# A change to a kernel

A Trainium2 kernel in raw Bass. Each change is traced through the code before it is run; then its result is given, and at the end why.

## The inputs

From the reference program:

~~~python
D_MODEL = 1024
BATCH = 1
SEQ = 256
DEPTH = 2
N_MIXERS = 2
N_DIFF_LAYERS = (DEPTH + 1) // 2
N_SWA_LAYERS = DEPTH // 2
DIFF_HEADS = 8
DIFF_HEAD_DIM = D_MODEL // DIFF_HEADS // 2
DIFF_Q_BLOCK = 128
SWA_Q_HEADS = 16
SWA_KV_HEADS = 4
SWA_GROUP = SWA_Q_HEADS // SWA_KV_HEADS
SWA_HEAD_DIM = D_MODEL // SWA_Q_HEADS
WINDOW = 128
SWA_BLOCK = WINDOW
ROPE_DIM = 64
ROPE_THETA = 10000.0
D_FF = 2816
CONV_WIDTH = 3
PLE_DIM = 256
EPS = 1e-6
DEPTH_2 = 1
HEAD_DIM = 64
DIL_GROUPS = ((128, 1), (512, 4), (2048, 16))
DIL_HEADS_PER_GROUP = 4
N_DIL_HEADS = DIL_HEADS_PER_GROUP * len(DIL_GROUPS)
N_SB_HEADS = 8
DIL_WIDTH = N_DIL_HEADS * HEAD_DIM
DIL_OUT_WIDTH = DIL_HEADS_PER_GROUP * HEAD_DIM
SB_WIDTH = N_SB_HEADS * HEAD_DIM
D_FF_2 = 4 * D_MODEL
BLOCK = 128
RMS_EPS = 1e-6
NEG_INF = -1e30
IN_COLS = 3 * DIL_WIDTH + 3 * SB_WIDTH + 2 * D_MODEL
_drawn_inputs = setup_inputs
def setup_inputs(seed=0):
    out = dict(first_inputs(seed))
    for name, value in second_inputs(seed + 1).items():
        if name != "x":
            out[name + "_2"] = value
    return out
def setup_inputs(seed=0):
    import zlib
    import numpy as np
    out = dict(_drawn_inputs(seed))
    spreads = {}
    factors = {'ple_norm': 5.33,
     'swa_sinks': 8.0,
     'ffn_conv_b': 3.091,
     'norm_mix_g_2': 5.211,
     'b_gate_2': 8.0,
     'norm_mlp_g_2': 3.229,
     'norm_final_g_2': 2.871}
    for name, (base, spread) in spreads.items():
        noise = np.random.default_rng([zlib.crc32(name.encode()), seed]).standard_normal(out[name].shape)
        drawn = base * np.exp(spread * noise) if base else spread * noise
        out[name] = __import__('jax').numpy.asarray(drawn.astype(out[name].dtype))
    for name, factor in factors.items():
        out[name] = (out[name] * factor).astype(out[name].dtype)
    return out
~~~

## The kernel

This version passes the check below. Parts that the changes do not touch are left out, as marked.

~~~python
import math
from contextlib import ExitStack
import numpy as np
import concourse.bass as bass
from concourse import mybir
F32 = mybir.dt.float32
F32R = mybir.dt.float32r
BF16 = mybir.dt.bfloat16
I32 = mybir.dt.int32
ALU = mybir.AluOpType
ACT = mybir.ActivationFunctionType
AX = mybir.AxisListType
P = 128
SEQ = 256
T = SEQ // P
D = 1024
KD = D // P
HALF = 512
HD = 64
# ... lines 20 to 54 left out
C_ID = 0
# ... lines 56 to 74 left out
def three_layer_kernel(nc, x, p, positions, attn_norm, ffn_norm, ple_norm, final_norm, diff_w_qkv,
# ... lines 76 to 79 left out
    with ExitStack() as ctx:
        def sb(name, shape, dt=F32):
            return ctx.enter_context(nc.sbuf_tensor(name, shape, dt))
        def sem(name):
            return ctx.enter_context(nc.semaphore(name))
# ... lines 85 to 107 left out
        sinks = sb("sinks", [P, 16])
        stat = sb("stat", [P, 400])
        identb = sb("identb", [P, P], BF16)
        maskb = sb("maskb", [P, 2, P], BF16)
        zerob = sb("zerob", [P, P], BF16)
        scr = sb("scr", [P, 10368])
        ps = ctx.enter_context(nc.psum_tensor("ps", [P, 8, HALF], F32))
        ident = tab[:, C_ID:C_ID + P]
        xhi, xlo = xs[:, :, 0, :], xs[:, :, 1, :]
        def region(first, size, pattern=None, **kw):
            v = scr[:, first:first + size]
            return v.rearrange(pattern, **kw) if pattern else v
        ss = stat[:, 0:18]
        rstd = stat[:, 18:36]
        nhalf = stat[:, 36:44]
        nlam = stat[:, 44:45]
        subg = stat[:, 45:46]
        lam2 = stat[:, 46:48]
        posf = stat[:, 48:50]
# ... lines 127 to 137 stand in the diff
        nmax2 = stat[:, 338:346]
        esum2 = stat[:, 346:354]
        rsum2 = stat[:, 354:362]
        ssg = stat[:, 363:365]
        rboth = stat[:, 365:367]
        rtmp = stat[:, 367:369]
# ... lines 144 to 146 left out
        qS = region(0, 2048, "p (a c) -> p a c", c=SEQ)
        kT = region(2048, 2048, "p (a c) -> p a c", c=SEQ)
        vtm = region(4096, 2048, "p (t c) -> p t c", t=T)
        rotA = region(6144, 1024, "p (t c) -> p t c", t=T)
        rotB = region(7168, 1024, "p (t c) -> p t c", t=T)
        Eb = region(8192, 1024, "p (b j c) -> p b j c", b=2, j=2)
# ... lines 153 to 158 stand in the diff
        trg = region(4096, 4 * P, "p (a c) -> p a c", a=4)
        lamb = region(4608, 4 * HD, "p (a d) -> p a d", a=4)
        cgv = region(0, 2048, "p (b g c) -> p b g c", b=2, g=2)
        sgl = region(2048, 1024, "p (b c) -> p b c", b=2)
        hid = region(3072, 1024, "p (b c) -> p b c", b=2)
        usc = region(4096, 2048, "p (b g c) -> p b g c", b=2, g=2)
        ulow = region(7168, 1024, "p (g c) -> p g c", g=2)
        ga = pp[:, :, :].rearrange("p t (m c) -> p (t m) c", c=SEQ)
        gb = region(0, 2048, "p (m c) -> p m c", c=SEQ)
        mB = region(2048, 2048, "p (j c) -> p j c", c=HALF)
        qTa = region(2048, 1536, "p (a c) -> p a c", c=SEQ)
        kTa = region(3584, 1536, "p (a c) -> p a c", c=SEQ)
        va = region(5120, 1536, "p (t c) -> p t c", t=T)
        qTb = region(6656, 1024, "p (a c) -> p a c", c=SEQ)
        kTb = region(7680, 1024, "p (a c) -> p a c", c=SEQ)
        vb = region(8704, 1024, "p (t c) -> p t c", t=T)
# ... lines 175 to 177 left out
        sba = region(0, 1024)
        ETs = region(1024, 1024)
        dlL = region(6656, 3072, "p (b c) -> p b c", b=2)
        ETb = xn.rearrange("p t c -> p (t c)")[:, 0:1536]
        rel = region(0, 1536, "p (b c) -> p b c", b=3)
        rsq = region(1536, 1536, "p (b c) -> p b c", b=3)
        hg = pp
        gfin = region(6144, D)
        gmid = region(6144, D)
# ... lines 187 to 238 left out
        t_ready = sem("t_ready")
        t_free = sem("t_free")
        s_ready = sem("s_ready")
        max_ready = sem("max_ready")
        exp_ready = sem("exp_ready")
        mix_ready = sem("mix_ready")
# ... lines 245 to 250 stand in the diff
        swa_hi_ready = sem("swa_hi_ready")
        sinkexp_ready = sem("sinkexp_ready")
        orstd_ready = sem("orstd_ready")
        on_ready = sem("on_ready")
        sb_hi_ready = sem("sb_hi_ready")
# ... lines 256 to 287 left out
        def column(m, i):
            return slice(m, m + 1) if i is None else bass.ds(i * (2 * FFN_TURN) + m, 1)
# ... lines 290 to 295 left out
        IN2.append(("vb", 0, u, 2))
        u += 2
        for kind, cols in (("qb", 512), ("kb", 512)):
            for j in range(cols // 256):
                IN2.append((kind, j, u, 1))
                u += 1
        for kind in ("qa", "ka"):
            for j in range(3):
                IN2.append((kind, j, u, 1))
                u += 1
        IN2.append(("va0", 0, u, 2))
        IN2.append(("va1", 0, u + 2, 2))
        u += 3
        for j in range(8):
            IN2.append(("gl", j, u, 1))
# ... lines 311 to 313 left out
        for kind, j, u, nb in IN2:
# ... lines 315 to 318 left out
            in2_bank.append(banks[0])
            in2_need.append(max(last_use.get(b, 0) for b in banks))
            done += nb
            in2_count.append(done)
            for b in banks:
                last_use[b] = done
        in2_at = {f"{kind}{j}": n for n, (kind, j, _, _) in enumerate(IN2)}
# ... lines 326 to 328 left out
                      [[(6, 0), (6, SEQ), (3, 0)], [(7, 0), (7, SEQ), (3, SEQ)]]]
        BLOCKS = [(qt, i) for qt in range(2) for i in range(4)]
        N_A = 8
        SWA_BLOCKS = [(g, qt, r, 2 * ip) for g in range(2) for qt in range(2) for ip in range(2) for r in range(2)]
        T_ORDER = [f"0{name}{t}" for name in ("q0", "k0") for t in range(T)]
# ... lines 334 to 342 stand in the diff
            T_ORDER += [f"2D{s}{n}" for n in range(qt + 2)]
        T_USE = {name: n for n, name in enumerate(T_ORDER)}
        PP_BANK = ((0, 2), (2, 0))
        TB, OB = 4, 5
        S_AT = {"A": 0, "B": 8, "1": 16, "S": 32, "D": 40}
        with nc.Block() as block:
            @block.sync
            def _(sp):
# ... lines 351 to 353 left out
                def load_trig():
# ... lines 355 to 357 left out
                    sp.dma_start(sinks[:, :], swa_sinks[0].partition_broadcast(P)).then_inc(trig_loaded, 16)
# ... lines 359 to 468 left out
            def _(pool):
                steps = [0]
                def settle(ins):
                    steps[0] += 1
                    ins.then_inc(pool_step, 1)
                    pool.wait_ge(pool_step, steps[0])
# ... lines 475 to 477 left out
                def norm_rstd(n):
                    for t in range(T):
# ... lines 480 to 484 left out
                        if n in (1, 4):
                            pool.wait_ge(ident_loaded, 16)
                            pool.wait_ge(rstd_ready, c + 1)
                            pool.tensor_scalar(diag[:, t, :], ident, r, None, ALU.mult).then_inc(diag_ready, 1)
# ... lines 489 to 507 left out
                for t in range(T):
# ... lines 509 to 516 left out
                    pool.tensor_scalar(diag[:, t, :], ident, rboth[:, t:t + 1], None, ALU.mult).then_inc(diag_ready, 1)
# ... lines 518 to 535 left out
            def _(act):
# ... lines 537 to 544 left out
                def split_half(count=1):
                    for _ in range(count):
                        u, a = split[0], half[0]
                        cols = slice(a * UNIT // 2, (a + 1) * UNIT // 2)
                        if a == 0:
                            act.wait_ge(raw_full[u % RAW], 16 * (u // RAW + 1))
                            act.wait_ge(weights_used, u - RING + 1)
                        ins = act.activation(whi[:, u % RING, cols], raw[:, u % RAW, cols], ACT.Copy)
                        ins.then_inc(hi_ready if a else hi_half, 1)
                        split[0] += a
                        half[0] = 1 - a
# ... lines 556 to 566 left out
                def copy_T(dst, src, scale=1.0):
                    act.wait_ge(t_ready, tcount[0] + 1)
                    if scale == 1.0:
                        act.activation(dst, src, ACT.Copy).then_inc(t_free, 1)
                    else:
                        act.activation(dst, src, ACT.Copy, scale=scale).then_inc(t_free, 1)
                    tcount[0] += 1
# ... lines 574 to 580 left out
                def norm_hi(n, t, hf):
                    for b in (2 * hf, 2 * hf + 1):
                        act.wait_ge(xT_ready, KD * n + 4 * t + b + 1)
                        for k in (2 * b, 2 * b + 1):
                            g = GAIN[n] + k
                            act.activation(xhi[:, k, t * P:(t + 1) * P],
                                           ps[:, 4 + b, (k % 2) * SEQ + t * P:(k % 2) * SEQ + (t + 1) * P],
                                           ACT.Identity, scale=vecT[:, g:g + 1]).then_inc(xhi_ready, 1)
                def norm_sumsq(n, t):
# ... lines 590 to 594 left out
                    act.activation(xn[:, t, :], h[:, t, :], ACT.Square, accum_out=ss[:, c:c + 1]).then_inc(sumsq_ready, 1)
# ... lines 596 to 602 left out
                def rms_row(n):
                    act.wait_ge(rB_T, n + 1)
                    act.activation(rB[:, :], ps[:, (0, 0, 7)[n], 0:SEQ], ACT.Copy).then_inc(rB_ready, 1)
                    if n == 2:
                        act.activation(rBq[:, :], ps[:, 7, 0:SEQ], ACT.Copy, scale=0.125).then_inc(rB_ready, 1)
                def ple_proj(l, hf):
                    u = U0[f"pp{l}"]
                    if hf == 0:
                        act.wait_ge(tile0_done, TM[f"pp{l}"])
                    else:
                        act.wait_ge(weights_used, u + 1)
                    for t in range(T):
                        act.activation(pp[:, t, hf * HALF:(hf + 1) * HALF], ps[:, PP_BANK[l][hf] + t, :], ACT.Copy)\
                            .then_inc(pp_ready, 1)
# ... lines 617 to 621 left out
                def gate(l, after):
                    n = 3 + 3 * l
                    def bank(t, hf):
# ... lines 625 to 627 left out
                        act.activation(xn[:, t, hf * HALF:(hf + 1) * HALF], ps[:, 2 * t + hf, :], ACT.Sigmoid,
                                       scale=rstd[:, c:c + 1]).then_inc(gate_ready, 1)
# ... lines 630 to 692 left out
                def block_exp(b):
                    a = b % 2
                    act.wait_ge(max_ready, b - a + 2)
                    for j in range(2):
                        ins = act.activation(Eb[:, a, j, :], ps[:, 6 + j, a * SEQ:(a + 1) * SEQ], ACT.Exp,
                                             bias=nmax[:, b, j:j + 1], scale=1.0, accum_out=esum[:, b, j:j + 1])
                    ins.then_inc(exp_ready, 1)
                def o_copy0(st, s):
# ... lines 701 to 704 left out
                    act.activation(junk, ps[:, OB, 0:P], ACT.Square, scale=rsum[:, b, 0:1],
                                   accum_out=oss[:, st, qt, i:i + 1])
                    act.activation(xn[:, qt, c:c + P], ps[:, OB, 0:P], ACT.Identity, scale=rsum[:, b, 0:1])\
                        .then_inc(o_read, 1)
                first = raw[:, 0, :].rearrange("p (k n) -> p k n", k=4)
                act.dma_start(tab[:, 0:P], table[:, 0:P]).then_inc(ident_loaded, 16)
                act.dma_start(first[:, 0:2], rows(diff_w_qkv[0], 0, 2, 0, HALF)).then_inc(first_half, 16)
                act.dma_start(first[:, 2:4], rows(diff_w_qkv[0], 2, 2, 0, HALF)).then_inc(raw_full[0], 16)
# ... lines 713 to 735 left out
                act.activation(lam2, lam2, ACT.Exp).then_inc(lam_exps, 1)
# ... lines 737 to 741 left out
                def copy_qs(tiles, t):
                    copy_T(qS[:, tiles, t * P:(t + 1) * P], ps[:, TB, :].rearrange("p (a c) -> p a c", c=P), 0.125)
# ... lines 744 to 763 left out
                def o_hi(first, nt, count, qt, scaled):
# ... lines 765 to 767 left out
                    if scaled:
                        act.activation(dst, src, ACT.Identity, scale=subg).then_inc(ohi_ready, 1)
# ... lines 770 to 773 left out
                for s in range(0, N_A, 2):
                    more = s + 2 < N_A
# ... lines 776 to 796 left out
                split_half()
                v_copy(HALF, "qkv0.5", u + 11, 2)
                for s in range(0, N_A, 2):
                    more = s + 2 < N_A
                    at_copy0()
                    if more:
                        split_half()
                        block_exp(10 + s)
                    o_copy0(1, s)
                    if more:
# ... lines 807 to 812 left out
                    split_half()
                    if s in (0, 2):
                        ple_proj(0, s // 2)
# ... lines 816 to 829 left out
                preload(5, ACT.Exp)
                copy_k(slice(0, 2), 0)
                ahead(u + 2)
                copy_k(slice(0, 2), 1)
                ahead(u + 3)
                for t in range(T):
# ... lines 836 to 882 stand in the diff
                ahead(U0["wo1"] + 3)
                ffn(1)
                boundary(5)
                ahead(U0["ffn1"] + 32)
                ahead(U0["gate1"])
# ... lines 888 to 891 left out
                for t in range(T):
                    act.wait_ge(hg_ready, t + 1)
                    act.wait_ge(sumsq_ready, 13 + t)
                    act.activation(xn[:, t, :], hg[:, t, :], ACT.Square, accum_out=ssg[:, t:t + 1]).then_inc(sumsqg_ready, 1)
# ... lines 896 to 898 left out
                def sb_sigmoids(s):
                    pr, qt = SB_PAIRS[s]
                    nk = P * (qt + 1)
                    act.wait_ge(s_ready, S_AT["S"] + 2 * s + 2)
                    for buf, sign in ((sbm, -1.0), (sbp, 1.0)):
                        ins = act.activation(buf[:, 0:4 * nk].rearrange("p (j c) -> p j c", j=2), ps[:, 6:8, 0:2 * nk],
                                             ACT.Sigmoid, scale=sign)
                    ins.then_inc(sb_l, 1)
                def sb_copy(s, part):
                    copy_T(ETs[:, part * HALF:(part + 1) * HALF], ps[:, TB, :])
                def sb_hi(s):
                    pr, qt = SB_PAIRS[s]
                    act.wait_ge(o_ready, S_AT["S"] + 2 * s + 2)
                    act.activation(ohi[:, pr:pr + 2, qt * P:(qt + 1) * P], ps[:, OB, 0:2 * P].rearrange("p (a c) -> p a c", c=P),
                                   ACT.Copy).then_inc(sb_hi_ready, 1)
                def dil_exp(s):
                    pr, qt = DIL_PAIRS[s]
                    n = 3 * (qt + 1) * P
                    act.wait_ge(max_ready, MAX2 + s + 1)
                    for j in range(2):
                        v = dlL[:, s % 2, j * n:(j + 1) * n]
                        ins = act.activation(v, v, ACT.Exp, bias=nmax2[:, 2 * s + j:2 * s + j + 1], scale=1.0,
                                             accum_out=esum2[:, 2 * s + j:2 * s + j + 1])
                    ins.then_inc(exp_ready, 1)
# ... lines 923 to 925 left out
                def dil_hi(s):
                    pr, qt = DIL_PAIRS[s]
                    act.wait_ge(o_ready, S_AT["D"] + s + 1)
# ... lines 929 to 1013 left out
                def last_squares(t, c0, c1, n, parts):
                    act.wait_ge(h_ready, 4 * 7 + parts)
                    act.activation(xn[:, t, c0:c1], h[:, t, c0:c1], ACT.Square, accum_out=ssl[:, n:n + 1]).then_inc(sumsq_ready, 1)
                def last_half(t, c0, gains):
                    act.wait_ge(rstd_ready, 17 + t)
                    act.wait_ge(gained, gains)
                    act.activation(xn[:, t, c0:D], pp[:, t, c0:D], ACT.Copy, scale=rstd[:, 16 + t:17 + t]).then_inc(out_act, 1)
# ... lines 1021 to 1031 left out
            def _(dve):
                split = [0]
                steps = [0]
                def settle(ins):
                    steps[0] += 1
                    ins.then_inc(dve_step, 1)
                    dve.wait_ge(dve_step, steps[0])
# ... lines 1039 to 1043 left out
                def split_half(count=1):
                    for _ in range(count):
                        u, a = split[0], half[0]
                        cols = slice(a * UNIT // 2, (a + 1) * UNIT // 2)
                        if a:
                            dve.wait_ge(hi_ready, u + 1)
                        elif u == 0:
                            dve.wait_ge(first_cast, 1)
                        else:
                            halved[0] += 1
                            dve.wait_ge(hi_half, halved[0])
                        ins = dve.tensor_tensor(wlo[:, u % RING, cols], raw[:, u % RAW, cols], whi[:, u % RING, cols].bitcast(F32),
                                                ALU.subtract)
                        if a:
                            ins.then_inc(lo_ready, 1)
                        elif u < 2:
                            ins.then_inc(first_lo, 1)
                        split[0] += a
                        half[0] = 1 - a
# ... lines 1063 to 1083 left out
                def residual(name, u, t, hf):
                    res_done(name, u, t, hf)
                    v = h[:, t, hf * HALF:(hf + 1) * HALF]
                    dve.tensor_tensor(v, ps[:, 2 * t + hf, :], v, ALU.add).then_inc(h_ready, 1)
# ... lines 1088 to 1139 left out
                def rope_cos(c, t, name, u, bank, heads):
                    w = heads * HD
                    per_head, paired, wide = rope_views(name, heads)
                    tile_done(name, u, t)
                    if c:
                        dve.wait_ge(t_ready, ROPE_T[c - 1] + t + 1)
                    dve.tensor_tensor(paired(rotA[:, t, 0:w]), per_head(ps[:, bank + t, 0:w]), wide(cosr[:, t, :]), ALU.mult)
                def rope_sin(c, t, name, u, bank, heads):
                    w = heads * HD
                    per_head, paired, wide = rope_views(name, heads)
                    src = ps[:, bank + t, 0:w]
                    for hf in range(2):
                        a = hf * HD // 2
                        b = HD // 2 - a
                        ins = dve.tensor_tensor(paired(rotB[:, t, 0:w])[:, :, :, a:a + HD // 2],
                                                per_head(src)[:, :, :, b:b + HD // 2],
                                                wide(sinr[:, t, a:a + HD // 2]), ALU.mult)
                    if name == "qkv1.0":
                        ins = dve.tensor_scalar(vtm[:, t, 0:256], ps[:, bank + t, 256:512], rstd[:, 6 + t:7 + t], None, ALU.mult)
                    ins.then_inc(rope_read, 1)
                def rope_add(c, t, heads):
                    w = heads * HD
                    dve.wait_ge(rope_read, 2 * c + t + 1)
                    dve.tensor_tensor(rotA[:, t, 0:w], rotA[:, t, 0:w], rotB[:, t, 0:w], ALU.add).then_inc(rope_ready, 1)
                def rope_mul(c, t, name, u, bank, heads):
                    rope_cos(c, t, name, u, bank, heads)
                    rope_sin(c, t, name, u, bank, heads)
                    rope_add(c, t, heads)
                ROPE_T = [T_USE[n] for n in ("0q00", "0k00", "0q10", "0k10", "1k0", "1q00", "1q10")]
                def gate(l, t, hf):
# ... lines 1170 to 1175 left out
                    dve.tensor_tensor(h[:, t, cols], h[:, t, cols], xn[:, t, cols], ALU.add).then_inc(h_ready, 1)
                def ffn(l):
                    u0 = U0[f"ffn{l}"]
                    def sums(it, gv, i=None):
                        scaled_up = usc[:, it % 2, gv, :].rearrange("p (j c) -> p j c", j=2)
                        dve.wait_ge(low_read[l], at(2 * it + gv + 1, 2 * FFN_TURN, i))
                        dve.tensor_tensor(scaled_up, ps[:, 4 + 2 * gv:6 + 2 * gv, 0:SEQ],
                                          ulow[:, gv, :].rearrange("p (j c) -> p j c", j=2), ALU.add).then_inc(summed[l], 1)
# ... lines 1184 to 1188 left out
                    def taps(it, gv, i=None):
                        buf = it % 2
                        dve.wait_ge(mid_ready[l], at(2 * it + gv + 1, 2 * FFN_TURN, i))
                        for j in range(2):
# ... lines 1193 to 1195 left out
                            dve.scalar_tensor_tensor(v, usc[:, buf, gv, o:o + SEQ - 1], cwT[:, l, 0, m], v,
                                                     ALU.mult, ALU.add).then_inc(tap_done[l], 1)
# ... lines 1198 to 1241 left out
                def pair_max(b):
                    dve.wait_ge(s_ready, b + 2)
                    dve.tensor_reduce(nmax[:, b:b + 2, :], ps[:, 6:8, :].rearrange("p j (b c) -> p b j c", b=2), AX.X, ALU.max,
                                      negate=True).then_inc(max_ready, 2)
                def block_mix(s):
                    dve.wait_ge(exp_ready, s + 1)
                    settle(dve.reciprocal(rsum[:, s], esum[:, s]))
                    settle(dve.scalar_tensor_tensor(mixc[:, s:s + 1], esum[:, s, 0:1], nlam, rsum[:, s, 1:2], ALU.mult, ALU.mult))
                    dve.scalar_tensor_tensor(Ac[:, s % 2, :], Eb[:, s % 2, 1, :], mixc[:, s:s + 1], Eb[:, s % 2, 0, :],
                                             ALU.mult, ALU.add).then_inc(mix_ready, 1)
                def o_norm(st, qt):
                    dve.wait_ge(orstd_ready, 2 * st + qt + 1)
                    v = xn[:, qt, st * HALF:(st + 1) * HALF].rearrange("p (d e) -> p d e", e=P)
                    dve.tensor_tensor(v, v, ors[:, st, qt, :].unsqueeze(2).broadcast_to([P, 4, P]), ALU.mult).then_inc(on_ready, 1)
# ... lines 1256 to 1305 left out
                dve.tensor_reduce(lam2, trg[:, 3, :].rearrange("p (a d) -> p a d", a=2), AX.X, ALU.add).then_inc(lam_sums, 1)
# ... lines 1307 to 1346 left out
                for s in range(0, N_A, 2):
# ... lines 1348 to 1361 left out
                    if s == 0:
                        rope_mul(2, 0, "qkv0.3", u + 7, 2, 8)
                    if s == 2:
                        split_half()
                    if s < 4:
                        split_half()
                pair_max(8)
                split_half()
# ... lines 1370 to 1372 left out
                split_half()
                o_norm(0, 1)
                for s in range(0, N_A - 2, 2):
                    pair_max(10 + s)
                    split_half()
# ... lines 1378 to 1383 left out
                    split_half()
                o_lo(4, 4, 2, 0, True)
                split_half()
                o_norm(1, 1)
                o_lo(4, 4, 3, 1, True)
                boundary(lambda t, hf: residual("wo0", U0["wo0"] + 3, t, hf), 1, first=(U0["wo0"] + 1,), second=(U0["wo0"] + 2,))
# ... lines 1390 to 1398 left out
                ahead(u)
                for t in range(T):
                    rope_mul(4, t, "qkv1.0", u + 1, 0, 4)
                ahead(u + 1)
                ahead(u + 2)
# ... lines 1404 to 1423 stand in the diff
                    dve.wait_ge(swa_hi_ready, s // 2 + 1)
                    dve.tensor_tensor(olo[:, m:m + 3:2, qt * P:(qt + 1) * P], ps[:, OB, 0:2 * P].rearrange("p (a c) -> p a c", c=P),
                                      ohi[:, m:m + 3:2, qt * P:(qt + 1) * P].bitcast(F32), ALU.subtract).then_inc(o_read, 2)
# ... lines 1427 to 1461 stand in the diff
                ffn_end(1)
                ahead(U0["ffn1"] + 32)
                for j in range(2):
                    ahead(U0["gate1"] + j)
                boundary(lambda t, hf: gate(1, t, hf), 6, (U0["in2"] - 1,), second=(U0["in2"] - 2,))
# ... lines 1467 to 1477 left out
                def in2_evac(n):
# ... lines 1479 to 1492 left out
                    dve.tensor_tensor(dst[:, 2 * (j % 4):2 * (j % 4) + 2, :], ps[:, bank, :].rearrange("p (m c) -> p m c", m=2),
                                      row[:, :].unsqueeze(1).broadcast_to([P, 2, SEQ]), ALU.mult).then_inc(in2_read, 1)
                def sb_block(s):
# ... lines 1496 to 1504 left out
                    pair = lambda v: v[:, 0:4 * nk].rearrange("p (j c) -> p j c", j=4)
                    dve.tensor_tensor(pair(sba), pair(sbp), sbc[:, :, SEQ - nk + 1:SEQ + 1], ALU.mult).then_inc(mix_ready, 1)
# ... lines 1507 to 1512 left out
                def dil_max(s):
                    pr, qt = DIL_PAIRS[s]
                    nk = P * (qt + 1)
                    dve.wait_ge(s_ready, S_AT["D"] + s + 1)
# ... lines 1517 to 1523 left out
                    dve.tensor_reduce(nmax2[:, 2 * s:2 * s + 2], dlL[:, s % 2, 0:6 * nk].rearrange("p (j c) -> p j c", j=2), AX.X,
                                      ALU.max, negate=True).then_inc(max_ready, 1)
                def dil_scale(s):
                    pr, qt = DIL_PAIRS[s]
                    n = 3 * (qt + 1) * P
                    dve.wait_ge(exp_ready, 32 + s + 1)
# ... lines 1530 to 1585 left out
                for j in range(4):
# ... lines 1587 to 1596 left out
                    dve.tensor_tensor(mB[:, j, :], mB[:, j, :], v, ALU.add).then_inc(merged, 1)
# ... lines 1598 to 1606 left out
                def square_lo(it, i=None):
# ... lines 1608 to 1611 left out
                    dve.tensor_tensor(up, ps[:, bank:bank + 2, 0:SEQ], up, ALU.add).then_inc(rsum_ready, 1)
# ... lines 1613 to 1634 left out
                def last_residual(t, bank, c0, c1):
                    v = h[:, t, c0:c1]
                    dve.scalar_tensor_tensor(v, ps[:, bank, 0:c1 - c0], r2[:, t:t + 1], v, ALU.mult, ALU.add).then_inc(h_ready, 1)
# ... lines 1638 to 1662 left out
            def _(pe):
                tuse = [0]
                def mm(o, l, r, start, stop):
                    return pe.matmul(o, l, r, start=start, stop=stop, skip_group_check=True)
# ... lines 1667 to 1800 left out
                pe.transpose(ps[:, 0, 0:16], stg[0:16, 5, :], ident[0:16, 0:16]).then_inc(gain0_T, 1)
# ... lines 1802 to 1875 left out
                def scores0(st, s):
                    if st or s:
                        pe.wait_ge(exp_ready, 8 * st + s)
                    for a in range(2):
                        qt, i = BLOCKS[s + a]
                        for j in range(2):
                            rows_ = slice(j * HD, (j + 1) * HD)
                            ins = mm(ps[:, 6 + j, a * SEQ:(a + 1) * SEQ], qS[rows_, 4 * st + i, qt * P:(qt + 1) * P],
                                     kT[rows_, 4 * st + i, :], True, True)
                    ins.then_inc(s_ready, 2)
# ... lines 1886 to 2063 left out
                def piece1(s):
                    if s < 2:
                        q1_piece(1, s + 2)
                    elif s < 6:
                        if s >= 4:
                            pe.wait_ge(rope_read, 9 + s)
                        ple_piece(1, s - 2)
                    elif s < 14:
                        if s == 6:
                            pe.wait_ge(pp_ready, 8)
                        if s in (6, 10):
                            pe.wait_ge(o_read, S_AT["1"] + s - 2)
                        wo_piece(1, (0, 1, 4, 5, 2, 3, 6, 7)[s - 6])
                def scores1(s):
                    g, qt, _, i = SWA_BLOCKS[s]
                    if s == 0:
                        pe.wait_ge(t_free, T_USE["1q00"] + 1)
                    if s == 4:
                        pe.wait_ge(t_free, T_USE["1q01"] + 1)
                    if s in (8, 12):
                        pe.wait_ge(t_free, T_USE[f"1q1{s // 4 - 2}"] + 1)
# ... lines 2085 to 2104 stand in the diff
                    for n in (s, s + 1):
                        g, qt, r, i = SWA_BLOCKS[n]
                        c = (2 * g + r) * HD
                        pe.wait_ge(t_free, T_USE[f"1A{n}"] + 1)
                        for k in range(2):
                            for j in range(2):
                                ins = mm(ps[j * HD:(j + 1) * HD, OB, r * P:(r + 1) * P], vtm[:, k, c:c + HD],
                                         ATs[:, n % 2, 2 * j + k, :], k == 0, k == 1)
                    ins.then_inc(o_ready, 2)
                scores1(0)
# ... lines 2115 to 2129 stand in the diff
                               (2, lambda: pv1(2 * N_A - 2)),
                               (4, lambda: pe.wait_ge(o_read, S_AT["1"] + 16))),
                        [(0, 0, 0), (0, 0, 1), (1, 0, 0), (1, 0, 1)] + BY_BANK[4:])
                ffn(1)
                gate(1)
                def in2(n, between=None):
# ... lines 2136 to 2143 left out
                    elif kind == "va1":
# ... lines 2145 to 2151 left out
                def scores_sb(s):
                    pr, qt = SB_PAIRS[s]
                    nk = P * (qt + 1)
                    for a in range(2):
                        for j in range(2):
                            rows_ = slice(j * HD, (j + 1) * HD)
                            ins = mm(ps[:, 6 + j, a * nk:(a + 1) * nk], qTb[rows_, pr + a, qt * P:(qt + 1) * P], kTb[rows_, pr + a, 0:nk],
                                     True, True)
                    ins.then_inc(s_ready, 2)
                def weights_T_sb(s, part):
                    t_begin(f"2S{s}{part}")
                    pe.wait_ge(mix_ready, 16 + s + 1)
                    for n in range(4):
                        c = part * HALF + n * P
                        ins = pe.transpose(ps[:, TB, n * P:(n + 1) * P], sba[:, c:c + P], ident)
                    ins.then_inc(t_ready, 1)
                def pv_sb(s):
                    pr, qt = SB_PAIRS[s]
                    pe.wait_ge(t_free, T_USE[f"2S{s}{qt}"] + 1)
                    pe.wait_ge(o_read, S_AT["S"] + 2 * s)
# ... lines 2172 to 2204 left out
                def scores_dil(s):
                    pr, qt = DIL_PAIRS[s]
                    nk = P * (qt + 1)
                    if s:
                        pe.wait_ge(max_ready, 32 + s)
                    for n in range(3):
                        for j in range(2):
                            g = (n + 2) % 3 if qt and j == 0 else n
                            rows_ = slice(j * HD, (j + 1) * HD)
# ... lines 2214 to 2220 left out
                    ins.then_inc(s_ready, 1)
# ... lines 2222 to 2229 left out
                def pv_dil(s):
                    pr, qt = DIL_PAIRS[s]
                    pe.wait_ge(t_free, T_USE[f"2D{s}{qt + 1}"] + 1)
                    pe.wait_ge(o_read, S_AT["D"] + s)
# ... lines 2234 to 2241 left out
                def sb_up(c, m):
# ... lines 2243 to 2245 left out
                    if c + m == 0:
                        pe.wait_ge(o_read, S_AT["S"] + 8)
# ... lines 2248 to 2269 left out
                pe.wait_ge(o_read, S_AT["D"] + 4)
# ... lines 2271 to 2303 left out
def kernel(**inputs):
# ... lines 2305 to 2308 left out
    for name in NAMES:
        a = np.ascontiguousarray(inputs[name])
        arrays[f"in_{name}"] = a
        args.append(nc.dram_tensor(f"in_{name}", a.shape, mybir.dt.from_np(a.dtype), kind="ExternalInput").ap())
    table = constants()
    arrays["in_table"] = table
    args.append(nc.dram_tensor("in_table", table.shape, F32, kind="ExternalInput").ap())
    args.append(nc.dram_tensor("out_0", (1, SEQ, D), F32, kind="ExternalOutput").ap())
# ... lines 2317 to 2319 left out
~~~

## The check

Each version is built for the chip and then run in the instruction-level simulator with its race detector on. The run must end, and the outputs must be finite and agree with the reference within bounds. A version can fail by a data race, a semaphore race, a deadlock, NaN or inf, wrong values, a read of memory that it has not written, or a refusal by the build. The simulator fills memory that was never written with NaN and refuses most reads of bytes that still belong to an earlier tile. The race detector takes semaphore waits and drains, with what follows from them, as order. Queue order serves between TensorE's matmuls and transposes, except in the row-tile case below; on another engine it does not order a compute instruction's write after an earlier compute instruction's read, whatever the distance. It also counts as data races, when nothing orders them, two engines on one PSUM bank and 32-partition quadrant, reads included; two matmuls from different row tiles of one tiling mode into one bank and quadrant; and two Pool instructions in which different Q7 cores both read or both write the same 16 partitions, the cores being counted from each operand's start partition. A wait on an engine's compute instruction covers its earlier compute instructions. Most reads of SBUF or PSUM bytes last written under another tensor's name are refused, padding included.

## Change 1, to the kernel above

~~~diff
--- before.py
+++ after.py
@@ -127,11 +127,13 @@
         nsink = stat[:, 50:66]
         nmax = stat[:, 66:98].rearrange("p (b j) -> p b j", j=2)
         esum = stat[:, 98:130].rearrange("p (b j) -> p b j", j=2)
+        nsink4 = nsink.rearrange("p (g r i) -> p g r i", g=2, r=2)
         rsum = stat[:, 130:162].rearrange("p (b j) -> p b j", j=2)
         mixc = stat[:, 162:178]
         oss = stat[:, 178:194].rearrange("p (s q d) -> p s q d", s=2, q=2)
         ors = stat[:, 194:210].rearrange("p (s q d) -> p s q d", s=2, q=2)
         sinkd = stat[:, 210:242].rearrange("p (b j) -> p b j", j=2)
+        sink4 = sinks[:, :].rearrange("p (g r i) -> p g r i", g=2, r=2)
         nmax1 = stat[:, 242:274].rearrange("p (b j) -> p b j", j=2)
         esum1 = stat[:, 274:306].rearrange("p (b j) -> p b j", j=2)
         rsum1 = stat[:, 306:338].rearrange("p (b j) -> p b j", j=2)
@@ -153,6 +155,7 @@
         Ac = region(9216, 512, "p (b c) -> p b c", b=2)
         ATd = region(9728, 512, "p (b k c) -> p b k c", b=2, k=2)
         ATs = region(9216, 1024, "p (b k c) -> p b k c", b=2, k=4)
+        Es = [region(first, 1024, "p (n c) -> p n c", n=4) for first in (8192, 2560)]
         junk = region(10240, P)
         stg = region(8192, 6 * P, "p (a c) -> p a c", a=6)
         pst = region(8960, 1024, "p (l t c) -> p l t c", l=2, t=2)
@@ -245,6 +248,7 @@
         o_ready = sem("o_ready")
         o_read = sem("o_read")
         scaled_e = sem("scaled_e")
+        sink_arg = sem("sink_arg")
         dil_scaled = sem("dil_scaled")
         dil_hi_ready = sem("dil_hi_ready")
         third_scored = sem("third_scored")
@@ -334,9 +338,9 @@
         T_ORDER += ["0A0", "0A1", "0A2", "0q10", "0q11", "0A3", "0k10", "0k11"] + [f"0B{n}" for n in range(4)]
         T_ORDER += [f"1{name}{t}" for name in ("k", "q0") for t in range(T)]
         for s in range(2 * N_A):
+            if s in (4, 6):
+                T_ORDER.append(f"1q1{s // 2 - 2}")
             T_ORDER.append(f"1A{s}")
-            if s in (5, 7):
-                T_ORDER.append(f"1q1{(s - 5) // 2}")
         for s, (pr, qt) in enumerate(SB_PAIRS):
             T_ORDER += [f"2S{s}{n}" for n in range(qt + 1)]
         for s, (pr, qt) in enumerate(DIL_PAIRS):
@@ -836,47 +840,43 @@
                     copy_qs(slice(0, 4), t)
                 split_half(2)
                 def swa_exp(s):
-                    act.wait_ge(max_ready, S_AT["1"] + s + 1)
-                    for j in range(2):
-                        ins = act.activation(Eb[:, s % 2, j, :], ps[:, 6 + s % 2, j * SEQ:(j + 1) * SEQ], ACT.Exp,
-                                             bias=nmax1[:, s, j:j + 1], scale=1.0, accum_out=esum1[:, s, j:j + 1])
-                    ins.then_inc(exp_ready, 1)
+                    act.wait_ge(max_ready, S_AT["1"] + s + 2)
+                    for n in range(4):
+                        b, j = s + n // 2, n % 2
+                        ins = act.activation(Es[s // 2 % 2][:, n, :], ps[:, 6 + n // 2, j * SEQ:(j + 1) * SEQ], ACT.Exp,
+                                             bias=nmax1[:, b, j:j + 1], scale=1.0, accum_out=esum1[:, b, j:j + 1])
+                    ins.then_inc(exp_ready, 2)
                 def sink_exp(s):
-                    g, qt, r, i = SWA_BLOCKS[s]
-                    for j in range(2):
-                        hd = 8 * g + 4 * r + i + j
-                        ins = act.activation(sinkd[:, s, j:j + 1], sinks[:, hd:hd + 1], ACT.Exp, bias=nmax1[:, s, j:j + 1], scale=1.0)
-                    ins.then_inc(sinkexp_ready, 1)
+                    act.wait_ge(sink_arg, s // 2 + 1)
+                    v = sinkd[:, s:s + 2, :]
+                    act.activation(v, v, ACT.Exp).then_inc(sinkexp_ready, 2)
                 def swa_hi(s):
                     g, qt, _, i = SWA_BLOCKS[s]
                     m = 4 * g + i // 2
                     act.wait_ge(o_ready, S_AT["1"] + s + 2)
                     act.activation(ohi[:, m:m + 3:2, qt * P:(qt + 1) * P], ps[:, OB, 0:2 * P].rearrange("p (a c) -> p a c", c=P),
                                    ACT.Copy).then_inc(swa_hi_ready, 1)
-                for s in range(2):
+                for s in (0, 2):
                     swa_exp(s)
                     sink_exp(s)
                 for s in range(0, 2 * N_A, 2):
-                    more = s + 2 < 2 * N_A
+                    if s in (4, 6):
+                        copy_qs(slice(4, 8), (s - 4) // 2)
                     copy_T(ATs[:, 0].rearrange("p k c -> p (k c)"), ps[:, TB, :])
+                    if s == 4:
+                        ple_proj(1, 0)
                     if s == 6:
                         ple_proj(1, 1)
-                    elif s != 4:
+                    if 2 <= s < 2 * N_A - 2:
+                        swa_exp(s + 2)
+                    copy_T(ATs[:, 1].rearrange("p k c -> p (k c)"), ps[:, TB, :])
+                    if 2 <= s < 2 * N_A - 2:
+                        sink_exp(s + 2)
+                    if s not in (4, 6):
                         split_half()
-                    copy_T(ATs[:, 1].rearrange("p k c -> p (k c)"), ps[:, TB, :])
-                    if more:
-                        for n in (s + 2, s + 3):
-                            swa_exp(n)
-                            sink_exp(n)
-                    else:
+                    if s in (2, 14):
                         split_half()
                     swa_hi(s)
-                    if s in (4, 6):
-                        copy_qs(slice(4, 8), (s - 4) // 2)
-                    if s == 4:
-                        ple_proj(1, 0)
-                    if s == 2:
-                        split_half()
                 ahead(U0["wo1"] + 2)
                 act.dma_start(gmid, final_norm.partition_broadcast(P)).then_inc(gmid_loaded, 16)
                 boundary(4)
@@ -1404,20 +1404,23 @@
                 for t in range(T):
                     rope_mul(5, t, "qkv1.1", u + 3, 2, 8)
                 def swa_max(s):
-                    g, qt, r, i = SWA_BLOCKS[s]
-                    hd = 8 * g + 4 * r + i
-                    dve.wait_ge(s_ready, S_AT["1"] + s + 1)
-                    sc = ps[:, 6 + s % 2, :].rearrange("p (j c) -> p j c", j=2)
-                    settle(dve.tensor_reduce(nmax1[:, s], sc, AX.X, ALU.max, negate=True))
-                    dve.tensor_tensor(nmax1[:, s], nmax1[:, s], nsink[:, hd:hd + 2], ALU.min).then_inc(max_ready, 1)
+                    g, qt, _, i = SWA_BLOCKS[s]
+                    dve.wait_ge(s_ready, S_AT["1"] + s + 2)
+                    pair = nmax1[:, s:s + 2, :]
+                    settle(dve.tensor_reduce(pair, ps[:, 6:8, :].rearrange("p r (j c) -> p r j c", j=2), AX.X, ALU.max, negate=True))
+                    dve.tensor_tensor(pair, pair, nsink4[:, g, :, i:i + 2], ALU.min).then_inc(max_ready, 2)
+                    dve.wait_ge(max_ready, S_AT["1"] + s + 2)
+                    dve.tensor_tensor(sinkd[:, s:s + 2, :], pair, sink4[:, g, :, i:i + 2], ALU.add).then_inc(sink_arg, 1)
                 def swa_scale(s):
-                    dve.wait_ge(exp_ready, S_AT["1"] + s + 1)
-                    dve.wait_ge(sinkexp_ready, s + 1)
-                    settle(dve.tensor_tensor(esum1[:, s], esum1[:, s], sinkd[:, s], ALU.add))
-                    settle(dve.reciprocal(rsum1[:, s], esum1[:, s]))
-                    for j in range(2):
-                        ins = dve.tensor_scalar(Eb[:, s % 2, j, :], Eb[:, s % 2, j, :], rsum1[:, s, j:j + 1], None, ALU.mult)
-                    ins.then_inc(scaled_e, 1)
+                    dve.wait_ge(exp_ready, S_AT["1"] + s + 2)
+                    dve.wait_ge(sinkexp_ready, s + 2)
+                    settle(dve.tensor_tensor(esum1[:, s:s + 2, :], esum1[:, s:s + 2, :], sinkd[:, s:s + 2, :], ALU.add))
+                    settle(dve.reciprocal(rsum1[:, s:s + 2, :], esum1[:, s:s + 2, :]))
+                    for n in range(4):
+                        v = Es[s // 2 % 2][:, n, :]
+                        ins = dve.tensor_scalar(v, v, rsum1[:, s + n // 2, n % 2:n % 2 + 1], None, ALU.mult)
+                        if n % 2:
+                            ins.then_inc(scaled_e, 1)
                 def swa_lo(s):
                     g, qt, _, i = SWA_BLOCKS[s]
                     m = 4 * g + i // 2
@@ -1427,35 +1430,25 @@
                 q2 = "qkv1.2", U0["qkv1"] + 5, 0, 8
                 ahead(u + 3)
                 swa_max(0)
-                swa_max(1)
                 split_half()
                 swa_scale(0)
-                swa_scale(1)
+                swa_max(2)
                 split_half()
+                swa_scale(2)
                 for s in range(0, 2 * N_A, 2):
-                    more = s + 2 < 2 * N_A
-                    if more:
+                    if 2 <= s < 2 * N_A - 2:
                         swa_max(s + 2)
-                        swa_max(s + 3)
-                        if s == 0:
-                            rope_cos(6, 0, *q2)
-                        elif s == 4:
-                            rope_cos(6, 1, *q2)
-                            rope_sin(6, 1, *q2)
-                        else:
-                            split_half()
+                    if s:
+                        swa_lo(s - 2)
+                    if s in (0, 2):
+                        rope_mul(6, s // 2, *q2)
+                    else:
+                        split_half()
+                    if 2 <= s < 2 * N_A - 2:
                         swa_scale(s + 2)
-                        swa_scale(s + 3)
-                    else:
-                        split_half(2)
-                    if s == 0:
-                        rope_sin(6, 0, *q2)
-                        rope_add(6, 0, 8)
-                    if s == 4:
-                        rope_add(6, 1, 8)
-                    swa_lo(s)
-                    if s == 10:
+                    if s in (10, 14):
                         split_half()
+                swa_lo(2 * N_A - 2)
                 boundary(lambda t, hf: residual("wo1", U0["wo1"] + 3, t, hf), 4, second=(U0["wo1"] + 2,))
                 ahead(U0["wo1"] + 3)
                 ffn(1)
@@ -2085,20 +2078,20 @@
                     pe.wait_ge(exp_ready, S_AT["1"] + s)
                     c = (1 - qt) * P
                     pair = [ps[:, 6 + r, :].rearrange("p (j c) -> p j c", j=2) for r in range(2)]
+                    for r in range(2):
+                        mm(pair[r][:, :, c:c + P], identb[:, :], maskb[:, qt, :].unsqueeze(1).broadcast_to([P, 2, P]), True, False)
                     for j in range(2):
                         for r in range(2):
                             rows_ = slice(r * HD, (r + 1) * HD)
-                            mm(pair[r][:, j, :], qS[rows_, 4 * g + i + j, qt * P:(qt + 1) * P], kT[rows_, g, :], j == 0, False)
-                    for r in range(2):
-                        mm(pair[r][:, :, c:c + P], identb[:, :], maskb[:, qt, :].unsqueeze(1).broadcast_to([P, 2, P]), False, True)\
-                            .then_inc(s_ready, 1)
+                            ins = mm(pair[r][:, j, :], qS[rows_, 4 * g + i + j, qt * P:(qt + 1) * P], kT[rows_, g, :], False, True)
+                    ins.then_inc(s_ready, 2)
                 def probs_T1(s):
                     t_begin(f"1A{s}")
                     pe.wait_ge(scaled_e, s + 1)
                     for j in range(2):
                         for k in range(2):
                             n = 2 * j + k
-                            ins = pe.transpose(ps[:, TB, n * P:(n + 1) * P], Eb[:, s % 2, j, k * P:(k + 1) * P], ident)
+                            ins = pe.transpose(ps[:, TB, n * P:(n + 1) * P], Es[s // 2 % 2][:, 2 * (s % 2) + j, k * P:(k + 1) * P], ident)
                     ins.then_inc(t_ready, 1)
                 def pv1(s):
                     pe.wait_ge(o_read, S_AT["1"] + s)
@@ -2115,15 +2108,22 @@
                 q1_piece(0, 3)
                 q1_piece(1, 0)
                 q1_piece(1, 1)
+                scores1(2)
                 for s in range(0, 2 * N_A - 2, 2):
-                    probs_T1(s)
-                    scores1(s + 2)
-                    probs_T1(s + 1)
-                    piece1(s)
-                    pv1(s)
                     if s in (4, 6):
                         qk_T(6, "1q1", (s - 4) // 2, flat_tiles((s - 4) // 2, 4))
-                    piece1(s + 1)
+                        piece1(s)
+                        probs_T1(s)
+                        piece1(s + 1)
+                        probs_T1(s + 1)
+                    else:
+                        probs_T1(s)
+                        piece1(s)
+                        probs_T1(s + 1)
+                        piece1(s + 1)
+                    if s + 4 < 2 * N_A:
+                        scores1(s + 4)
+                    pv1(s)
                 probs_T1(2 * N_A - 2)
                 wo_rest(1, 4, ((0, lambda: pe.wait_ge(o_read, S_AT["1"] + 12)),
                                (1, lambda: probs_T1(2 * N_A - 1)),
~~~

### Trace

1. The hunks, in order.
   - stat views: `nsink4` and `sink4` (the latter on `sinks`).
   - `Es`: two 1024-column buffers at scr 8192 and 2560.
   - Semaphore `sink_arg`.
   - `T_ORDER`: 1q10 moves before 1A4, and 1q11 before 1A6.
   - ACT: paired `swa_exp` and `sink_exp`, loop reordered. It touches Es, banks 4, 6, 7 and the PLE banks, and t_free, pp_ready, exp_ready, sinkexp_ready.
   - DVE: paired `swa_max` and `swa_scale`, loop reordered. It touches nmax1, sinkd, esum1, rsum1, Es, and max_ready, sink_arg, scaled_e.
   - PE: `scores1` writes the mask first and makes one s_ready increment of 2. `probs_T1` reads Es. The loop is reordered, with scores two pairs ahead.

2. Views and space. `nsink` is 16 wide, split 2x2x4. The old index 8g+4r+i+j equals `[g, r, i+j]`, so `i:i+2` over both r gives the same four heads. `Es[1]` covers 2560 to 3583. `kT` starts at 2048 with 256 columns per tile, and layer 1 reads `kT[rows_, g, :]` for g = 0, 1, which is 2048 to 2559. `qS` ends at 2048 and `vtm` starts at 4096. `Es[0]` ends at 9216, where `ATs` begins. Nothing live in layer 1 overlaps.

3. Mask first: does the accumulation still hold? The mask matmul with start=True clears the bits of its bank and overwrites 128 columns of each j. The score matmuls then run with start=False. The Trainium skill's PSUM page says such a matmul adds where the bit is set and overwrites where it is clear. Masked columns get mask + score, and the rest get score. Bank 6 sees only row group 0 of the 64-row matmuls, and bank 7 only row group 1. Values are as before.

4. Semaphore values for the pairs. `scores1(0)` needs exp_ready 16. `swa_max(0)` needs s_ready 18, and its min raises max_ready to 18. `swa_exp(0)` waits for 18 and raises exp_ready to 18, which is what `scores1(2)` waits for. At s = 0, `scores1(4)` needs 20, given by `swa_exp(2)` ahead of the ACT loop. At s = 10, `scores1(14)` needs 30, given by `swa_exp(12)` in that trip. These counts agree.

5. Same-engine dependencies on DVE. The reduce is settled. The sink add follows `dve.wait_ge(max_ready, S_AT["1"] + s + 2)`, which the min's own increment meets. `sink_exp(s)` waits for sink_arg s//2+1. `swa_scale` waits for exp_ready and sinkexp_ready at s+2. All are ordered. DVE's new add reads `sinks` directly; the waits after its DMA are in omitted lines, so no fault is claimed.

6. Es reuse. `swa_exp(4)` writes `Es[0]` in ACT trip s = 2, after ACT has waited on t_ready for 1A0 and 1A1, the transposes that read it. `swa_exp(6)` in trip 4 follows the 1A2 and 1A3 copies in the same way. The reuse is closed by `act.wait_ge(t_ready, tcount[0] + 1)`.

7. Split counts. ACT halves in the loop: old trips 0, 2, 2, 8, 10, 12, 14, 14; new the same eight. DVE halves: old trips 2, 6, 8, 10, 10, 12, 14, 14; new 4, 6, 8, 10, 10, 12, 14, 14. Only the first half moves, and lo_ready rises on the second half of a unit. If that moved half opens a unit, its completion stays in trip 6. Unit numbering is partly in omitted lines, and no fault shows.

8. TensorE order against `T_ORDER`. PE issues 1A0 to 1A3, then 1q10, 1A4, 1A5, 1q11, 1A6, 1A7. ACT copies in that same order: `copy_qs` first in trips 4 and 6, then two `copy_T`. The order agrees. `rope_mul(6, 0)` and `rope_mul(6, 1)` sit in DVE trips 0 and 2, so 1q10 and 1q11 find their data.

9. Trip s = 4 by hand. PE: `qk_T` for 1q10, `piece1(4)`, which waits for rope_read 13 (met in DVE trip 0), `probs_T1(4)`, `piece1(5)`, which waits for 14 (met in DVE trip 2), `probs_T1(5)`, then `scores1(8)`. ACT: `copy_qs`, copy of 1A4, `ple_proj(1, 0)`, which waits only for the first PLE tiles issued in trip 2, `swa_exp(6)`, copy of 1A5. This trip proceeds.

10. Trip s = 6 by hand. Can the PLE handshake form a circle, now that the piece precedes the transposes? PE issues:
   - `qk_T(6, "1q1", 1, ...)`
   - `piece1(6)`
   - `probs_T1(6)`

   Inside `piece1(6)` stands `if s == 6: pe.wait_ge(pp_ready, 8)`. ACT issues:
   - `copy_qs(slice(4, 8), 1)`
   - `copy_T(ATs[:, 0]...)`, which waits on t_ready for 1A6
   - `ple_proj(1, 1)`

11. Value of pp_ready there. Each `ple_proj` adds one per t, so 2. Layer 0 has two calls (s = 0 and 2 of its loop), giving 4. `ple_proj(1, 0)` in ACT trip 4 brings 6. The last 2 come from `ple_proj(1, 1)`, which ACT issues after the 1A6 copy. The wait for 8 therefore needs that call.

12. Following the circle. ACT at the 1A6 copy needs the t_ready increment at the end of `probs_T1(6)`. That instruction lies behind `pe.wait_ge(pp_ready, 8)` in PE's stream, and a wait holds everything after it. PE needs `ple_proj(1, 1)`, which lies behind ACT's copy of 1A6. Could 1q11 satisfy the copy's t_ready? No: `copy_qs` consumes that increment and tcount has moved on. In the old text PE issued `probs_T1(6)` and `probs_T1(7)` before `piece1(6)`, which kept the two apart. No printed line of another engine raises pp_ready.

13. Later places briefly. Trips 8 to 12 put each transpose before its own piece, and `swa_lo(s - 2)` raises o_read before `pv1(s)` needs it. They are never reached.

14. Weighing. Values, Es placement and pair counts hold on the printed lines. The unseen wait behind `sinks` is only a possibility. The circle between `pe.wait_ge(pp_ready, 8)` and ACT's 1A6 copy depends on no timing and closes on every schedule. The forecast is that the run stops in layer 1's attention loop at s = 6 with PE and ACT waiting on each other.

Verdict before the run: it deadlocks (chance of passing: 3 in 100).

### Result

The version deadlocked.

~~~text
DeadlockException: Deadlock detected!
simulate(): machine quiescent with 19 timeline(s) still parked — deadlock:
  Core 0: ACT waits for PE, PE waits for ACT.
  The program has branches, so an instruction said to be still to come may never run.
  Core 0: ACT is stuck at I-1668 (Activation, kernel.py:574): t_ready (Sem155) is 28 and must be >= 29. PE I-7044 (Matmult
~~~

## Trying a fix

Steps 10 to 12 found this fault. ACT's wait at `kernel.py:574`, `t_ready` 28 instead of 29, is the copy of 1A6, number 28 in `T_ORDER` counted from zero. The PE line is cut after `Matmult`; its wait is likely `pp_ready` for 8. `ple_proj(1, 1)` must precede that copy.

~~~diff
--- before.py
+++ after.py
@@ -863,9 +863,9 @@
                     if s in (4, 6):
                         copy_qs(slice(4, 8), (s - 4) // 2)
+                    if s == 6:
+                        ple_proj(1, 1)
                     copy_T(ATs[:, 0].rearrange("p k c -> p (k c)"), ps[:, TB, :])
                     if s == 4:
                         ple_proj(1, 0)
-                    if s == 6:
-                        ple_proj(1, 1)
                     if 2 <= s < 2 * N_A - 2:
                         swa_exp(s + 2)
~~~

`ple_proj(1, 1)` now waits only for `weights_used`, which the PLE pieces of PE's trip 4 should raise, so `pp_ready` reaches 8 before ACT needs 1A6. The wait for `o_read` 20 is met by `swa_lo(2)` in DVE trip 4. The order of copies and the counts stay. The remaining risk is a later circle over split halves in trips 6 and 10, or an unseen race on `sinks`; the printed half counts speak against the circle. Chance of passing: 86 in 100.

The patched version passed the check.

The pass confirms that the circle is gone and that the counts hold; the patched version was not run on a chip. The patch cures the fault by reordering ACT, whose 1A6 copy now also waits behind `ple_proj(1, 1)`. "`ple_proj(1, 1)` must precede that copy" is too strong: PE could issue `probs_T1(6)` before `piece1(6)`. That PLE pieces raise `weights_used`, and the doubts on split halves and `sinks`, rested on left-out lines.

## Why change 1 failed

The rule comes from the code: an engine stays at a wait and issues nothing behind it, so two waits whose increments each stand behind the other never end. The old kernel had the same wait, and ACT also copied 1A6 before `ple_proj(1, 1)`, but PE issued both transposes before `piece1(6)`. A chip would hang too (not run); the Trainium skill's page on debugging hangs lists unsatisfiable semaphore waits as a cause.

The trace in hindsight. The forecast was right, and steps 10 to 12 decided it. Step 7's "Unit numbering is partly in omitted lines" and step 5's unseen waits after the `sinks` DMA rested on left-out lines. The patched version keeps the changed split order, the DVE read of `sinks`, the mask-first matmuls and the `Es` buffers, so its pass settles these doubts for the simulator, not for the chip.

To carry over. When work on one engine is moved ahead of a signal that another engine awaits, list the waits inside the moved work. For each, check that the increments it needs, from whichever engine, do not themselves depend on that signal, directly or through a further wait.
